# A change to a kernel

A Trainium2 kernel in raw Bass. Each change is traced through the code before it is run; then its result is given, and at the end why.

## The inputs

From the reference program:

~~~python
D_MODEL = 1024
BATCH = 1
SEQ = 512
DEPTH = 2
NORM_EPS = 1e-6
D_FF = 2816
D_MIX = D_MODEL
MLA_HEADS = 8
MLA_NOPE_DIM = 64
MLA_ROPE_DIM = 32
MLA_V_DIM = 64
MLA_QK_DIM = MLA_NOPE_DIM + MLA_ROPE_DIM
MLA_Q_RANK = 256
MLA_KV_RANK = 128
MLA_WIDTH = MLA_HEADS * MLA_V_DIM
ROPE_THETA = 10000.0
Q_BLOCK = 128
CONV_WIDTH = D_MIX // 4
CONV_KERNEL = 31
HY_WIDTH = D_MIX - MLA_WIDTH - CONV_WIDTH
HY_ORDER = 2
HY_SHORT_KERNEL = 3
HY_EMB_DIM = 33
HY_FILTER_DIM = 64
HY_FAST_DECAY_PCT = 0.3
HY_SLOW_DECAY_PCT = 1.5
HY_DECAY_TARGET = 1e-2
HY_FILTER_OUT = HY_ORDER * 2 * HY_WIDTH
IN_MLA_Q = MLA_Q_RANK
IN_MLA_KV = MLA_KV_RANK
IN_MLA_KPE = MLA_ROPE_DIM
IN_CONV = 2 * CONV_WIDTH
IN_HY = (HY_ORDER + 1) * HY_WIDTH
OFF_Q = 0
OFF_KV = OFF_Q + IN_MLA_Q
OFF_KPE = OFF_KV + IN_MLA_KV
OFF_CONV = OFF_KPE + IN_MLA_KPE
OFF_HY = OFF_CONV + IN_CONV
IN_COLS = OFF_HY + IN_HY
DEPTH_2 = 1
SSM_EXPAND = 2
SSM_D_INNER = SSM_EXPAND * D_MODEL
SSM_HEAD_DIM = 64
SSM_N_GROUPS = 4
def setup_inputs(seed=0):
    out = dict(first_inputs(seed))
    for name, value in second_inputs(seed + 1).items():
        if name != "x":
            out[name + "_2"] = value
    return out
def setup_inputs(seed=0):
    import zlib
    import numpy as np
    out = dict(_drawn_inputs(seed))
    spreads = {}
    factors = {'conv_ln_b': 3.616, 'hy_filt_freq': 5.08, 'b_gate_2': 26.432, 'conv_b_2': 8.0}
    for name, (base, spread) in spreads.items():
        noise = np.random.default_rng([zlib.crc32(name.encode()), seed]).standard_normal(out[name].shape)
        drawn = base * np.exp(spread * noise) if base else spread * noise
        out[name] = __import__('jax').numpy.asarray(drawn.astype(out[name].dtype))
    for name, factor in factors.items():
        out[name] = (out[name] * factor).astype(out[name].dtype)
    return out
~~~

## The kernel

This version passes the check below. Parts that the changes do not touch are left out, as marked.

~~~python
from contextlib import ExitStack, contextmanager
import concourse.bass as bass
from concourse import mybir
from concourse.alu_op_type import AluOpType as ALU
import numpy as np
ACT = mybir.ActivationFunctionType
F32 = mybir.dt.float32
F32R = mybir.dt.float32r
AX_X = mybir.AxisListType.X
P = 128
T = 512
D = 1024
DC = D // P
F = 2816
FC = F // P
LAYERS = 2
EPS = 1e-6
BLOCK = 8
# ... lines 19 to 21 left out
LAYER_BLOCKS = 2 * FFN_BLOCKS + IN_BLOCKS + 4 + 8
HEADS, NOPE, ROPE, V_DIM = 8, 64, 32, 64
QK = NOPE + ROPE
# ... lines 25 to 32 left out
SCORE_BANKS = (4, 5, 6)
# ... lines 34 to 47 left out
HD, GROUPS = 128, 3
RES = 4
SG, SH, CH = 4, 8, T // P
SSM_TILES = 6
SSM_ORDER = (4, 5, 0, 1, 2, 3)
SSM_TAPS = 4
SECOND_AHEAD = 1 + GROUPS + 4 * (2 * GROUPS + 1) + 3 * GROUPS + SSM_TILES
GROUP_BLOCKS = 4 + SSM_TILES + 4
# ... lines 56 to 69 stand in the diff
           "taps_magnitude": 8, "even_ready": 8, "signal_ready": 2, "signal_timed": 4, "out_spec_ready": 4,
           "norm_summed": 2, "norm_split": 11, "norm_rms": 6, "q_copied": 8, "q_roped": 8, "k_copied": 4,
# ... lines 72 to 89 left out
class Engine:
    def __init__(self, engine, passed):
        self.engine, self.passed = engine, passed
        self.sem_inc, self.dma_start, self.Fori = engine.sem_inc, engine.dma_start, engine.Fori
    def wait_ge(self, sem, value):
        self.engine.wait_ge(sem, value)
        if not isinstance(value, int):
            self.engine.sem_inc(self.passed, 1)
class Counts:
    def __init__(self, engine):
        self.engine, self.value = engine, {}
    def at(self, sem):
        base, off = self.value.get(sem.name, (0, 0))
        return base + off
    def add(self, sem, k=1):
        base, off = self.value.get(sem.name, (0, 0))
        self.value[sem.name] = (base, off + k)
        return k
    def next(self, sem, k=1):
        self.add(sem, k)
        return self.at(sem)
    @contextmanager
    def loop(self, times, steps):
        before = dict(self.value)
        with self.engine.Fori(0, times) as i:
            for name, k in steps.items():
                base, off = before.get(name, (0, 0))
                self.value[name] = (i * k + base + off, 0)
            start = dict(self.value)
            yield i
        moved = {n: self.value[n][1] - start.get(n, (0, 0))[1] for n in self.value}
        moved = {n: k for n, k in moved.items() if k}
        assert moved == steps, f"a pass moves {moved}, said {steps}"
        for name, k in steps.items():
            base, off = before.get(name, (0, 0))
            self.value[name] = (base, off + k * times)
def build(nc, io):
    ctx = ExitStack()
    with ctx:
        def sb(name, shape, dt=F32, where=ctx):
            return where.enter_context(nc.sbuf_tensor(name, shape, dt))
        def sem(name):
            return ctx.enter_context(nc.semaphore(name))
        NB = io["w"].shape[0]
# ... lines 134 to 140 stand in the diff
        w_lo = sb("w_lo", [P, 2, BLOCK * P], F32R)
        x = sb("x", [P, DC, T])
        x_hi = sb("x_hi", [P, DC, T], F32R)
        x_lo = sb("x_lo", [P, DC, T], F32R)
        square = sb("square", [P, 4, T])
        square_sum = sb("square_sum", [P, T])
        rstd = sb("rstd", [P, T])
        ones = sb("ones", [P, P])
        eps = sb("eps", [P, 1])
        gains = sb("gains", [P, 10 * DC])
# ... lines 151 to 221 left out
        value_pairs = [[scaled[:, t, :] for t in range(2)],
                       [mla_v[:, 2 * t:2 * t + 2, :].rearrange("p t n -> p (t n)") for t in range(2)]]
# ... lines 224 to 229 stand in the diff
        tri = sb("tri", [P, 2 * P], F32, two_mem)
        att_mem = ExitStack()
        dt_rows = sb("dt_rows", [SG * SH, 5, T], F32, att_mem)
        a_exp = sb("a_exp", [SG * SH, 1], F32, att_mem)
        mask = sb("mask", [P, RES, T + 2 * P], F32, att_mem)
        turn2 = sb("turn2", [P, 2, T], F32, att_mem)
        rot = sb("rot", [P, 2, T], F32, att_mem)
        att_qk = sb("att_qk", [P, 2 * GROUPS, T], F32, att_mem)
        att_vt = sb("att_vt", [P, GROUPS, T], F32, att_mem)
        att_v = sb("att_v", [P, GROUPS, T], F32, att_mem)
        soft = sb("soft", [P, 2, T + 2 * P], F32, att_mem)
        soft_t = sb("soft_t", [P, 2, T + 2 * P], F32, att_mem)
# ... lines 242 to 249 stand in the diff
        ssm_mem = ExitStack()
        sel_hi = sb("sel_hi", [P, 12 * P], F32R, ssm_mem)
# ... lines 252 to 260 left out
        xbc_pad = sb("xbc_pad", [P, 2, T + SSM_TAPS - 1], F32, ssm_mem)
# ... lines 262 to 266 left out
        ssm_hi = sb("ssm_hi", [P, 4, T], F32R, ssm_mem)
        ssm_lo = sb("ssm_lo", [P, 4, T], F32R, ssm_mem)
# ... lines 269 to 286 left out
        w_rounded, w_split, w_begun = sem("w_rounded"), sem("w_split"), sem("w_begun")
# ... lines 288 to 292 left out
        dve_step, act_step = sem("dve_step"), sem("act_step")
        x_updated, x_rounded, x_squared, x_summed, x_split = (
            sem("x_updated"), sem("x_rounded"), sem("x_squared"), sem("x_summed"), sem("x_split"))
        sum_ready, rms_ready, both_means = sem("sum_ready"), sem("rms_ready"), sem("both_means")
# ... lines 297 to 305 left out
        dt_raw, dt_magnitude, dt_log, dt_done, dt_turned = (
            sem(n) for n in ("dt_raw", "dt_magnitude", "dt_log", "dt_done", "dt_turned"))
        dt_timed = sem("dt_timed")
        qk_ready, vt_ready, v_turned, v_timed = (
            sem(n) for n in ("qk_ready", "vt_ready", "v_turned", "v_timed"))
        soft_in, soft_shifted, soft_exp, soft_ready, soft_turned, soft_copied, soft_tail = (
            sem(n) for n in ("soft_in", "soft_shifted", "soft_exp", "soft_ready", "soft_turned",
# ... lines 313 to 319 stand in the diff
        sums_ready, rows_ready, rows_rounded, rows_split, gap_ready, left_ready = (
            sem(n) for n in ("sums_ready", "rows_ready", "rows_rounded", "rows_split", "gap_ready", "left_ready"))
# ... lines 322 to 334 left out
        tile_ready, tile_free = sem("tile_ready"), sem("tile_free")
# ... lines 336 to 357 left out
        def _(sp):
            sp.dma_start(gains[:], io["gains"]).then_inc(gains_loaded, 16)
# ... lines 360 to 364 left out
            for to, name in ((ident, "ident"), (rope_cols, "rope_cols"), (positions, "positions")):
                sp.dma_start(to[:], io[name]).then_inc(consts_loaded, 16)
# ... lines 367 to 376 left out
        def _(pool):
            nc.gpsimd.memset(ones[:], 1.0).then_inc(consts_set, 1)
            nc.gpsimd.memset(eps[:], EPS).then_inc(consts_set, 1)
            def split_block(n, i, s, reuse):
                pool.wait_ge(w_loaded[s], i * 16 + 16)
                pool.sem_inc(pool_passed, 1)
                if reuse:
                    pool.wait_ge(w_begun, n)
                    pool.sem_inc(pool_passed, 1)
# ... lines 386 to 388 left out
                nc.gpsimd.tensor_tensor(w_lo[:, s % 2, :], raw[:, s, :], w_hi[:, s % 2, :].bitcast(F32),
                                        ALU.subtract).then_inc(w_split, 1)
# ... lines 391 to 401 left out
            def decay_inputs(g):
                heads = lambda v: v.rearrange("p (h n) -> p h n", h=SH)
# ... lines 404 to 409 left out
            for g in range(SG):
                end = LAYERS * LAYER_BLOCKS + SECOND_AHEAD + (3 if g else 4) + g * GROUP_BLOCKS
# ... lines 412 to 416 left out
        def _(pe):
# ... lines 418 to 422 left out
            def take():
                pe.wait_ge(w_split, c.next(w_split))
                s = slot[0]
                slot[0] ^= 1
                fresh[0] = True
                return s
            def product(out, s, t, hi, lo, start, stop):
                hi_w, lo_w = w_hi[:, s, t * P:(t + 1) * P], w_lo[:, s, t * P:(t + 1) * P]
                first = nc.tensor.matmul(out, hi_w, hi, start=start, stop=False)
                if fresh[0]:
                    first.then_inc(w_begun, 1)
# ... lines 434 to 439 stand in the diff
                    if arriving and (k == 0 or k >= arriving):
                        pe.wait_ge(x_split, c.next(x_split, 1 if k else arriving))
                    last = product(out, s, k, x_hi[:, k, :], x_lo[:, k, :], k == 0, k == DC - 1)
                return last
            def sum_squares(to=SUM_BANK):
                pe.wait_ge(x_summed, c.next(x_summed, DC))
                nc.tensor.matmul(bank[to][:], ones[:], square_sum[:], start=True, stop=True
                                 ).then_inc(sum_ready, 1)
            def down(hi, lo, pairs, wait_inputs):
# ... lines 449 to 476 left out
            def ffn():
                def two_tiles(first=False):
                    for b in range(2):
                        pe.wait_ge(pair_free, c.next(pair_free))
                        project(bank[2 * b][:], arriving=5 if first and b == 0 else 0).then_inc(gate_ready, 1)
                        project(bank[2 * b + 1][:]).then_inc(up_ready, 1)
# ... lines 483 to 653 left out
            def scores(h, t):
                n = 4 * h + t
                if n % 16 >= 3:
                    after(probs_ready, n - 2)
                nc.tensor.matmul(bank[SCORE_BANKS[n % 3]][:], mla_q[0:QK, h % 4, t * P:(t + 1) * P],
                                 mla_k[0:QK, h % 4, :], start=True, stop=True).then_inc(scores_ready, 1)
# ... lines 660 to 727 left out
            def mixer():
# ... lines 729 to 735 left out
                pe.wait_ge(tile_free, c.at(tile_free) + 4)
                signal_transposes(0)
                frequencies(0, 0)
                pe.wait_ge(tile_free, c.at(tile_free) + len(RING))
# ... lines 740 to 778 left out
                    c.add(sem_, k)
            with c.loop(LAYERS, LAYER_STEPS["pe"]):
# ... lines 781 to 817 stand in the diff
                    if r >= 2:
                        pe.wait_ge(soft_shifted, c.next(soft_shifted))
                    rows = slice(r * P, (r + 1) * P)
                    nc.tensor.matmul(bank[r % 2][:], att_qk[:, 0, rows], att_qk[:, GROUPS, :],
                                     start=True, stop=True)
                    for g in (1, 2):
                        last = nc.tensor.matmul(bank[2 + r % 2][:, (g - 1) * P:g * P], att_qk[:, g, rows],
# ... lines 825 to 841 stand in the diff
                        g, key = (0, n) if n < RES else (n - RES + 1, r)
                        last = nc.tensor.matmul(bank[7][:, r * P:(r + 1) * P], att_v[:, g, key * P:(key + 1) * P],
# ... lines 844 to 851 stand in the diff
                projected[0] += 1
                if n >= len(FILL):
                    pe.wait_ge(proj_free, n + 1 - len(FILL))
# ... lines 855 to 868 stand in the diff
                xs = xbc[:, g % 2]
                tri_on = tri[:, 0:P]
# ... lines 871 to 957 left out
                else:
                    proj_tile()
                pe.wait_ge(y_taken, c.next(y_taken))
                norm_sum_matmul(4)
# ... lines 962 to 979 stand in the diff
                        at = (what * CH + t) * SG * SH
                        last = nc.tensor.transpose(bank[0][:, at:at + SG * SH],
                                                   dt_rows[:, what, t * P:(t + 1) * P],
# ... lines 983 to 989 stand in the diff
                    ssm_group(g)
# ... lines 991 to 995 left out
                pe.wait_ge(proj_free, projected[0])
# ... lines 997 to 1002 left out
        def _(act):
# ... lines 1004 to 1006 left out
            def prepare(m, stage, wait):
# ... lines 1008 to 1010 left out
                nc.scalar.activation(x_hi[:, m, :], x[:, m, :], ACT.Copy, scale=g).then_inc(x_rounded, 1)
# ... lines 1012 to 1016 left out
            def rms():
                act.wait_ge(sum_ready, c.next(sum_ready))
                nc.scalar.activation(rstd[:], bank[SUM_BANK][:], ACT.Sqrt, bias=eps[:], scale=1.0 / D
                                     ).then_inc(rms_ready, 1)
            def hidden_tile(to):
# ... lines 1022 to 1024 left out
                nc.scalar.activation(to, hidden[:], ACT.Copy).then_inc(hidden_rounded, 1)
# ... lines 1026 to 1033 left out
            def load_filters(l):
                for to, src in ((layer_cols, io["layer_cols"][bass.ds(l, 1)].rearrange("a p n -> p (a n)")),
                                (filt_z, io["filt_z"]),
                                (filt_w, io["filt_w"][bass.ds(l, 1)].rearrange("a p n -> p (a n)"))):
                    act.dma_start(to[:], src).then_inc(filt_loaded, 16)
# ... lines 1039 to 1068 left out
            def link(ins, done=act_step):
                ins.then_inc(done, c.add(done))
                act.wait_ge(done, c.at(done))
# ... lines 1072 to 1083 left out
            def mixer(l, stage):
# ... lines 1085 to 1216 left out
                for i in range(CT):
                    act.wait_ge(norm_scaled, c.next(norm_scaled))
                    nc.scalar.activation(y[:, i, :], scaled[:, i, :], ACT.Silu,
                                         bias=layer_cols[:, LN_B + i:LN_B + i + 1]).then_inc(ln_out, 1)
# ... lines 1221 to 1231 left out
            def second_mixer():
                for to, name in ((cols2, "cols2"), (tri, "tri"), (mask, "mask"), (turn2, "turn2")):
                    act.dma_start(to[:], io[name]).then_inc(two_loaded, 16)
                act.wait_ge(x_summed, c.at(x_summed))
                for m in range(DC):
                    if m >= 4:
                        act.wait_ge(x_summed, c.next(x_summed))
                    at = 9 * DC + m
                    nc.scalar.activation(square[:, m % 4, :], x[:, m, :], ACT.Square, scale=gains[:, at:at + 1]
# ... lines 1241 to 1247 stand in the diff
                nc.scalar.activation(rstd[:], mean, ACT.Sqrt).then_inc(rms_ready, 1)
                act.wait_ge(two_loaded, c.next(two_loaded, 64))
                heads = SG * SH
                act.wait_ge(dt_raw, c.next(dt_raw))
                link(nc.scalar.activation(dt_rows[:, 1, :], dt_rows[:, 0, :], ACT.Abs))
# ... lines 1253 to 1261 stand in the diff
                    def exponentials(r):
                        act.wait_ge(soft_shifted, c.next(soft_shifted))
                        nc.scalar.activation(soft[:, r % 2, :], soft[:, r % 2, :], ACT.Exp,
                                             bias=soft_shift[:, r % 2:r % 2 + 1],
                                             accum_out=soft_sum[:, r % 2:r % 2 + 1]).then_inc(soft_exp, 1)
                    exponentials(0)
                    for r in range(RES):
                        act.wait_ge(soft_turned, c.next(soft_turned))
                        nc.scalar.activation(soft_t[:, r % 2, 0:T], bank[5][:], ACT.Copy).then_inc(soft_copied, 1)
                        act.wait_ge(soft_turned, c.next(soft_turned))
                        nc.scalar.activation(soft_t[:, r % 2, T:T + 2 * P], bank[6][:, 0:2 * P], ACT.Copy
                                             ).then_inc(soft_tail, 1)
                        if r + 1 < RES:
# ... lines 1275 to 1282 stand in the diff
                                     bank[0][:, 0:2 * CH * SG * SH], ACT.Copy).then_inc(dt_timed, 1)
                act.wait_ge(group_loaded, c.next(group_loaded, 16))
                nc.scalar.activation(ident_hi[:], ident[:], ACT.Copy).then_inc(sel_rounded, 1)
                nc.scalar.activation(after_hi[:], tri[:, P:2 * P], ACT.Copy).then_inc(sel_rounded, 1)
                nc.scalar.activation(sel_hi[:], sel[:], ACT.Copy).then_inc(sel_rounded, 1)
# ... lines 1288 to 1302 left out
                def ssm_group(g):
                    act.wait_ge(rows_ready, c.next(rows_ready))
                    nc.scalar.activation(a_rows[0:SH, :], bank[1][0:SH, :], ACT.Copy).then_inc(rows_rounded, 1)
# ... lines 1306 to 1313 left out
                    for pair in range(4):
# ... lines 1315 to 1319 left out
                        for b in range(2):
                            at, h = 2 * (pair % 2) + b, 2 * pair + b
                            for ch in range(CH):
                                rows = slice(ch * P, (ch + 1) * P)
                                last = nc.scalar.activation(reach[:, at, rows], bank[b][:, rows], ACT.Exp,
                                                            bias=a_own[:, ch, h:h + 1])
# ... lines 1326 to 1332 left out
                    else:
                        for m in range(DC):
                            act.wait_ge(att_gate_in, c.next(att_gate_in))
                            nc.scalar.activation(gate_logits(m), gate_logits(m), ACT.Sigmoid,
                                                 bias=cols2[:, SG * GROUP_COLS + 8 + m:SG * GROUP_COLS + 9 + m]
# ... lines 1338 to 1341 left out
                for m in range(DC):
                    act.wait_ge(gate_logit, c.next(gate_logit))
                    nc.scalar.activation(gate_a[:, m % 2, :], gate_a[:, m % 2, :], ACT.Sigmoid,
                                         bias=cols2[:, SG * GROUP_COLS + m:SG * GROUP_COLS + m + 1]
# ... lines 1346 to 1363 left out
        def _(dve):
# ... lines 1365 to 1367 left out
            def link(ins, done=dve_step):
                ins.then_inc(done, c.add(done))
                dve.wait_ge(done, c.at(done))
# ... lines 1371 to 1516 left out
            def mixer(stage):
# ... lines 1518 to 1708 left out
                def first_done():
                    y_update(0, 1)
                    dve.sem_inc(signal_ready, 1)
                def hyena_done():
                    y_update(1, 1)
                    dve.sem_inc(norm_in, 1)
# ... lines 1715 to 1722 left out
                dve.wait_ge(dve_step, tap_at[1])
                def branches_done():
                    y_update(1, 0)
                    dve.sem_inc(ln_in, 1)
# ... lines 1727 to 1744 left out
                remainders((4, 5))
                scale_tiles([y[:, 6 + i, :] for i in range(2)], OUT_NORM + 6, late_rms)
# ... lines 1747 to 1784 stand in the diff
                    link(nc.vector.scalar_tensor_tensor(w[:, 0:T], bank[r % 2][:], HD ** -0.5, mask[:, r, 0:T],
                                                        ALU.mult, ALU.add))
                    link(nc.vector.scalar_tensor_tensor(w[:, T:T + 2 * P], bank[2 + r % 2][:, 0:2 * P], HD ** -0.5,
                                                        mask[:, r, T:T + 2 * P], ALU.mult, ALU.add))
                    link(nc.vector.reduce_max(soft_max[:, r % 2:r % 2 + 1], w, AX_X))
                    link(nc.vector.tensor_scalar(soft_shift[:, r % 2:r % 2 + 1], soft_max[:, r % 2:r % 2 + 1],
                                                 -1.0, None, ALU.mult), soft_shifted)
                def over_sum(r):
                    dve.wait_ge(soft_exp, c.next(soft_exp))
                    link(nc.vector.reciprocal(soft_max[:, r % 2:r % 2 + 1], soft_sum[:, r % 2:r % 2 + 1]))
# ... lines 1795 to 1814 stand in the diff
                projected[0] += 1
                dve.wait_ge(proj_ready, c.next(proj_ready))
                link(nc.vector.tensor_tensor(dst, bank[FILL[n % len(FILL)]][:], rstd[:], ALU.mult), proj_free)
            def z_tile(i):
                proj_out(z_act[:, i, :])
                dve.sem_inc(z_scaled, 1)
            def conv_tile(k):
                proj_out(xbc_pad[:, k % 2, SSM_TAPS - 1:])
            def conv_taps(g, k):
                i, src = SSM_ORDER[k], xbc_pad[:, k % 2]
                out, w = xbc[:, g % 2, i, :], g * GROUP_COLS + G_CONV_W + i * SSM_TAPS
                bias = g * GROUP_COLS + G_CONV_B + i
                link(nc.vector.tensor_scalar(out, src[:, 0:T], cols2[:, w:w + 1], cols2[:, bias:bias + 1],
                                             ALU.mult, ALU.add))
                for j in range(1, SSM_TAPS):
                    link(nc.vector.scalar_tensor_tensor(out, src[:, j:j + T], cols2[:, w + j:w + j + 1], out,
                                                        ALU.mult, ALU.add),
                         conv_in if j == SSM_TAPS - 1 else dve_step)
            def gate_logits(m):
                return xbc[:, SG % 2, m, :] if m < SSM_TILES else xbc_pad[:, m % 2, SSM_TAPS - 1:]
# ... lines 1835 to 1840 stand in the diff
                    projected[0] += 1
                    dve.wait_ge(proj_ready, c.next(proj_ready))
                    if g == 0:
                        link(nc.vector.tensor_copy(ssm_sum[:, m, :], b[:]), proj_free)
                    else:
                        link(nc.vector.tensor_tensor(ssm_sum[:, m, :], ssm_sum[:, m, :], b[:], ALU.add), proj_free)
            def ssm_group(g):
                more = g + 1 < SG
                xs, at_g = xbc[:, g % 2], g * GROUP_COLS
                heads = lambda v: v.rearrange("p (h n) -> p h n", h=SH)
# ... lines 1851 to 1930 left out
                dve.sem_inc(norm_summed, 1)
# ... lines 1932 to 1944 left out
                else:
                    att_gate(6)
                    att_gate(7)
                    for m in range(DC):
                        dve.wait_ge(att_gate_open, c.next(att_gate_open))
                        link(nc.vector.tensor_tensor(att_sum[:, m, :], att_sum[:, m, :], gate_logits(m), ALU.mult))
# ... lines 1951 to 1996 stand in the diff
                    ssm_group(g)
                def gate_tile(m):
                    proj_out(gate_a[:, m % 2, :])
                    dve.sem_inc(gate_logit, 1)
                for m in range(DC):
# ... lines 2002 to 2010 left out
                    link(nc.vector.tensor_tensor(merged_lo[:, m, :], merged[:], merged_hi[:, m, :].bitcast(F32),
# ... lines 2012 to 2019 stand in the diff
            link(nc.vector.tensor_tensor(gains[:, 6 * DC:7 * DC], gains[:, 6 * DC:7 * DC], gains[:, 9 * DC:10 * DC],
# ... lines 2021 to 2047 left out
def tiles_of(w):
    k, m = w.shape
    return w.reshape(k // P, P, m // P, P).transpose(0, 2, 1, 3)
def block_of(tiles):
    tiles = list(tiles)
    tiles += [np.zeros((P, P), np.float32)] * (BLOCK - len(tiles))
    return np.stack(tiles, 1).reshape(P, BLOCK * P)
# ... lines 2055 to 2069 left out
def mixer_blocks(w_in, w_qb, w_kvb, w_out):
# ... lines 2071 to 2077 left out
    for g in range(2):
        heads = range(4 * g, 4 * g + 4)
# ... lines 2080 to 2131 left out
    return waves(even_first(np.arange(T, dtype=np.float64)), np.arange(0, T, 2, dtype=np.float64)).astype(np.float32)
def transforms():
# ... lines 2134 to 2146 stand in the diff
    wide, narrow = slice(g * T, (g + 1) * T), slice(g * P, (g + 1) * P)
    return width_blocks(w_b[:, narrow]) + width_blocks(w_c[:, narrow]) + width_blocks(w_x[:, wide])
def group_out(w_out, g):
    t = tiles_of(w_out[g * T:(g + 1) * T])
    return [block_of(t[k, m + a] for a in range(2) for k in range(4)) for m in range(0, DC, 2)]
def second_blocks(i):
# ... lines 2153 to 2162 stand in the diff
        if g:
            out += [beside[0], beside[1], ahead[0], beside[2]] + ahead[1:5] + [beside[3]] + ahead[5:]
        else:
            out += beside[0:3] + [ahead[0], beside[3]] + ahead[1:]
        beside = group_out(i["w_ssm_out_2"][0], g)
# ... lines 2168 to 2175 left out
        at = g * GROUP_COLS
# ... lines 2177 to 2210 left out
    after = np.where(tri > 0, 0.0, MASKED).astype(np.float32)
    return {"mask": mask, "turn2": turn, "sel": sel.reshape(P, 12 * P),
            "tri": np.concatenate([tri, after], 1)}
def arrange(i):
# ... lines 2215 to 2222 left out
    gains = [columns(i[n][l]) for l in range(LAYERS) for n in ("ffn1_norm", "mix_norm", "ffn2_norm")]
# ... lines 2224 to 2256 left out
~~~

## The check

Each version is built for the chip and then run in the instruction-level simulator with its race detector on. The run must end, and the outputs must be finite and agree with the reference within bounds. A version can fail by a data race, a semaphore race, a deadlock, NaN or inf, wrong values, a read of memory that it has not written, or a refusal by the build. The simulator fills memory that was never written with NaN and refuses most reads of bytes that still belong to an earlier tile.

## Change 1, to the kernel above

~~~diff
--- before.py
+++ after.py
@@ -56,14 +56,6 @@
 MASKED = -1e30
 G_CONV_W, G_CONV_B, G_SKIP, G_NORM, GROUP_COLS = np.cumsum([0, SSM_TILES * SSM_TAPS, SSM_TILES, 4, 4]).tolist()
 DT_COLS = SG * GROUP_COLS + 16
-SLOT_STEPS = {
-    "pe": {"w_split": 10, "tile_free": 9, "vt_ready": 3, "v_timed": 3, "soft_ready": 4, "soft_copied": 4,
-           "soft_tail": 4, "soft_shifted": 4, "att_split": 1, "acc_free": 8, "qk_ready": 6},
-    "act": {"v_turned": 3, "soft_shifted": 4, "soft_turned": 8, "att_mixed": 1},
-    "dve": {"acc_free": 8, "tile_free": 9, "dve_step": 18, "tile_ready": 9, "soft_in": 4,
-           "soft_shifted": 4, "soft_exp": 4, "soft_ready": 4, "att_rounded": 1, "att_split": 1,
-           "acc_ready": 8, "qk_ready": 6},
-}
 LAYER_STEPS = {
     "pe": {"pair_free": 44, "w_split": 158, "x_split": 24, "x_summed": 24, "hidden_split": 44, "tile_free":
            14, "ln_in": 1, "ln_squared": 2, "layer_loaded": 96, "filt_sine": 3, "spec_free": 4,
@@ -134,7 +126,9 @@
         bank = [ctx.enter_context(nc.psum_tensor(f"bank{i}", [P, 512], F32)) for i in range(8)]
         RING = (5, 6, 7, 0, 1, 2, 3)
         SUM_BANK = 4
-        VALUE_BANKS = (3, SUM_BANK, 5)
+        VALUE_BANKS = (6, 7, 3)
+        VALUE_TILE_BANK = 4
+        FIRST_SUM_BANKS = (3, 2)
         FILL = (5, 6, 7)
         raw = sb("raw", [P, RAW, BLOCK * P])
         w_hi = sb("w_hi", [P, 2, BLOCK * P], F32R)
@@ -224,6 +218,10 @@
         latent_hi, latent_lo = ([xs[:, k, :] for k in (4, 5, 6)] for xs in (x_hi, x_lo))
         two_mem = ExitStack()
         att_sum = sb("att_sum", [P, DC, T], F32, two_mem)
+        att_out_mem = ExitStack()
+        att_hi = sb("att_hi", [P, 4, T], F32R, att_out_mem)
+        att_lo = sb("att_lo", [P, 4, T], F32R, att_out_mem)
+        att_out_mem.close()
         ssm_sum = sb("ssm_sum", [P, DC, T], F32, two_mem)
         cols2 = sb("cols2", [P, SG * GROUP_COLS + 16 + 2], F32, two_mem)
         dt_time = sb("dt_time", [P, 2, CH, SG * SH], F32, two_mem)
@@ -242,8 +240,6 @@
         soft_max = sb("soft_max", [P, 2], F32, att_mem)
         soft_shift = sb("soft_shift", [P, 2], F32, att_mem)
         soft_sum = sb("soft_sum", [P, 2], F32, att_mem)
-        att_hi = sb("att_hi", [P, T], F32R, att_mem)
-        att_lo = sb("att_lo", [P, T], F32R, att_mem)
         mean = rot[:, 0, :]
         first_rms = sb("first_rms", [P, T], F32, att_mem)
         att_mem.close()
@@ -313,7 +309,6 @@
                              "soft_copied", "soft_tail"))
         att_mixed, att_rounded, att_split = (
             sem(n) for n in ("att_mixed", "att_rounded", "att_split"))
-        acc_ready, acc_free = sem("acc_ready"), sem("acc_free")
         proj_ready, proj_free = sem("proj_ready"), sem("proj_free")
         conv_in, conv_out, z_scaled, z_out = (
             sem(n) for n in ("conv_in", "conv_out", "z_scaled", "z_out"))
@@ -434,6 +429,10 @@
                     fresh[0] = False
                 nc.tensor.matmul(out, hi_w, lo, start=False, stop=False)
                 return nc.tensor.matmul(out, lo_w, hi, start=False, stop=stop)
+            def project_part(out, s, first, end):
+                for k in range(first, end):
+                    last = product(out, s, k, x_hi[:, k, :], x_lo[:, k, :], k == 0, k == DC - 1)
+                return last
             def project(out, arriving=0):
                 s = take()
                 for k in range(DC):
@@ -781,37 +780,26 @@
                 ffn_with_filters()
                 mixer()
                 ffn()
-            def accumulate(hi, lo, tiles):
-                per = BLOCK // tiles
-                for m in range(DC):
-                    if m % per == 0:
-                        s = take()
-                    pe.wait_ge(acc_free, c.next(acc_free))
-                    for k in range(tiles):
-                        last = product(bank[m % 4][:], s, (m % per) * tiles + k, hi[k], lo[k],
-                                       k == 0, k == tiles - 1)
-                    last.then_inc(acc_ready, 1)
-            def ring_tiles(n_tiles):
-                for n in range(n_tiles):
-                    if n == 3:
-                        pe.wait_ge(acc_free, c.at(acc_free) + 4)
-                    pe.wait_ge(tile_free, c.next(tile_free))
-                    project(bank[RING[n % len(RING)]][:]).then_inc(tile_ready, 1)
-            def value_tile(b):
-                pe.wait_ge(tile_free, c.next(tile_free))
-                pe.wait_ge(tile_free, c.at(tile_free) + len(RING) - 1)
-                project(bank[b][:]).then_inc(tile_ready, 1)
-            def attention_slot(more):
-                pe.wait_ge(tile_free, c.at(tile_free) + len(RING))
-                ring_tiles(2 * GROUPS)
-                pe.wait_ge(vt_ready, c.next(vt_ready, GROUPS))
+            def attention_slot(j):
+                more = j < 3
+                for n in range(2 * GROUPS):
+                    if n == VALUE_TILE_BANK:
+                        pe.wait_ge(vt_ready, c.next(vt_ready, GROUPS))
+                    project(bank[n][:]).then_inc(tile_ready, 1)
+                pe.wait_ge(att_split, c.next(att_split))
+                pe.wait_ge(qk_ready, c.at(qk_ready) + VALUE_BANKS[2] + 1)
                 for g in range(GROUPS):
-                    if VALUE_BANKS[g] == RING[0]:
-                        pe.wait_ge(tile_free, c.at(tile_free) + len(RING) + 1 - 2 * GROUPS)
                     for t in range(RES):
                         last = nc.tensor.transpose(bank[VALUE_BANKS[g]][:, t * P:(t + 1) * P],
                                                    att_vt[:, g, t * P:(t + 1) * P], ident[:])
                     last.then_inc(v_turned, 1)
+                def beside(n):
+                    if more:
+                        if n:
+                            pe.wait_ge(vt_ready, c.at(vt_ready) + n)
+                        project(bank[VALUE_TILE_BANK][:]).then_inc(tile_ready, 1)
+                pe.wait_ge(qk_ready, c.at(qk_ready) + VALUE_TILE_BANK + 1)
+                beside(0)
                 pe.wait_ge(v_timed, c.next(v_timed, GROUPS))
                 pe.wait_ge(qk_ready, c.next(qk_ready, 2 * GROUPS))
                 def scores(r):
@@ -825,17 +813,22 @@
                                                 att_qk[:, GROUPS + g, rows], start=True, stop=True)
                     last.then_inc(soft_in, 1)
                 scores(0)
+                scores(1)
+                if more:
+                    beside(1)
+                else:
+                    project(bank[VALUE_TILE_BANK][:]).then_inc(tile_ready, 1)
                 for r in range(RES):
-                    if r + 1 < RES:
-                        scores(r + 1)
                     pe.wait_ge(soft_ready, c.next(soft_ready))
                     for n in range(RES + 2):
                         to = bank[5][:, n * P:(n + 1) * P] if n < RES else bank[6][:, (n - RES) * P:(n - RES + 1) * P]
                         last = nc.tensor.transpose(to, soft[:, r % 2, n * P:(n + 1) * P], ident[:])
                         if n == RES - 1 or n == RES + 1:
                             last.then_inc(soft_turned, 1)
-                    if more and r < GROUPS:
-                        value_tile(SUM_BANK)
+                    if r + 2 < RES:
+                        scores(r + 2)
+                    if r == 2:
+                        beside(2)
                     pe.wait_ge(soft_copied, c.next(soft_copied))
                     pe.wait_ge(soft_tail, c.next(soft_tail))
                     for n in range(RES + 2):
@@ -844,8 +837,6 @@
                                                 soft_t[:, r % 2, n * P:(n + 1) * P], start=n == 0, stop=n == RES + 1)
                 last.then_inc(att_mixed, 1)
                 c.add(soft_shifted, 2)
-                pe.wait_ge(att_split, c.next(att_split))
-                accumulate([att_hi[:]], [att_lo[:]], 1)
             projected = [0]
             def fill_bank():
                 n = projected[0]
@@ -855,14 +846,14 @@
                 return bank[FILL[n % len(FILL)]]
             def proj_tile():
                 project(fill_bank()[:]).then_inc(proj_ready, 1)
-            def out_block(waits=0):
+            def out_block(waits=0, hi=ssm_hi, lo=ssm_lo):
                 s = take()
                 if waits:
                     pe.wait_ge(norm_split, c.next(norm_split, waits))
                 for m in range(2):
                     to = fill_bank()
                     for k in range(4):
-                        last = product(to[:], s, 4 * m + k, ssm_hi[:, k, :], ssm_lo[:, k, :], k == 0, k == 3)
+                        last = product(to[:], s, 4 * m + k, hi[:, k, :], lo[:, k, :], k == 0, k == 3)
                     last.then_inc(proj_ready, 1)
             def ssm_group(g):
                 own = slice(g * SH, (g + 1) * SH)
@@ -962,18 +953,22 @@
                 for n in range(4 if g == 0 else 5 if g + 1 < SG else 3):
                     proj_tile()
             def second_mixer():
-                pe.wait_ge(tile_free, c.next(tile_free))
-                project(bank[RING[0]][:], arriving=1).then_inc(tile_ready, 1)
-                sum_squares()
-                for b in RING[1:1 + GROUPS]:
-                    pe.wait_ge(tile_free, c.next(tile_free))
-                    project(bank[b][:]).then_inc(tile_ready, 1)
-                    if b == RING[1]:
-                        sum_squares(1)
-                with c.loop(3, SLOT_STEPS["pe"]):
-                    attention_slot(True)
-                attention_slot(False)
-                pe.wait_ge(acc_free, c.at(acc_free) + 4)
+                project(bank[5][:], arriving=1).then_inc(tile_ready, 1)
+                project(bank[6][:]).then_inc(tile_ready, 1)
+                sum_squares(FIRST_SUM_BANKS[0])
+                project(bank[7][:]).then_inc(tile_ready, 1)
+                s = take()
+                project_part(bank[VALUE_TILE_BANK][:], s, 0, 2)
+                sum_squares(FIRST_SUM_BANKS[1])
+                project_part(bank[VALUE_TILE_BANK][:], s, 2, DC).then_inc(tile_ready, 1)
+                pe.wait_ge(both_means, 1)
+                pe.wait_ge(rms_ready, 3 * LAYERS + 1)
+                for j in range(4):
+                    attention_slot(j)
+                proj_tile()
+                pe.wait_ge(att_split, c.next(att_split))
+                for m in range(0, DC, 2):
+                    out_block(hi=att_hi, lo=att_lo)
                 pe.wait_ge(dt_done, c.next(dt_done, 2))
                 for what in range(2):
                     for t in range(CH):
@@ -983,7 +978,7 @@
                                                    ident[0:SG * SH, 0:SG * SH])
                 last.then_inc(dt_turned, 1)
                 pe.wait_ge(dt_timed, c.next(dt_timed))
-                for n in range(SSM_TILES):
+                for n in range(2, SSM_TILES):
                     proj_tile()
                 pe.wait_ge(sel_rounded, c.next(sel_rounded, 3))
                 for g in range(SG):
@@ -1241,7 +1236,7 @@
                                          ).then_inc(x_squared, 1)
                 c.add(x_summed, 4)
                 act.wait_ge(sum_ready, c.next(sum_ready))
-                nc.scalar.activation(first_rms[:], bank[SUM_BANK][:], ACT.Sqrt, bias=eps[:], scale=1.0 / D
+                nc.scalar.activation(first_rms[:], bank[FIRST_SUM_BANKS[0]][:], ACT.Sqrt, bias=eps[:], scale=1.0 / D
                                      ).then_inc(rms_ready, 1)
                 act.wait_ge(both_means, 1)
                 c.add(sum_ready)
@@ -1253,9 +1248,7 @@
                 link(nc.scalar.activation(dt_rows[:, 1, :], dt_rows[:, 1, :], ACT.Exp, scale=-1.0))
                 nc.scalar.activation(a_exp[:], cols2[0:heads, DT_COLS + 1:DT_COLS + 2], ACT.Exp
                                      ).then_inc(dt_magnitude, 1)
-                act.wait_ge(dt_log, c.next(dt_log))
-                nc.scalar.activation(dt_rows[:, 3, :], dt_rows[:, 2, :], ACT.Ln).then_inc(dt_magnitude, 1)
-                with c.loop(4, SLOT_STEPS["act"]):
+                for j in range(4):
                     for g in range(GROUPS):
                         act.wait_ge(v_turned, c.next(v_turned))
                         nc.scalar.activation(att_v[:, g, :], bank[VALUE_BANKS[g]][:], ACT.Copy).then_inc(v_timed, 1)
@@ -1275,8 +1268,10 @@
                             exponentials(r + 1)
                     act.wait_ge(att_mixed, c.next(att_mixed))
                     turned = bank[7][:].rearrange("p (r i) -> p i r", r=RES)
-                    nc.scalar.activation(att_hi[:].rearrange("p (i r) -> p i r", r=RES), turned, ACT.Copy
+                    nc.scalar.activation(att_hi[:, j, :].rearrange("p (i r) -> p i r", r=RES), turned, ACT.Copy
                                          ).then_inc(att_rounded, 1)
+                act.wait_ge(dt_log, c.next(dt_log))
+                nc.scalar.activation(dt_rows[:, 3, :], dt_rows[:, 2, :], ACT.Ln).then_inc(dt_magnitude, 1)
                 act.wait_ge(dt_turned, c.next(dt_turned))
                 act.dma_start(sel[:], io["sel"]).then_inc(group_loaded, 16)
                 nc.scalar.activation(dt_time[:].rearrange("p a c h -> p (a c h)"),
@@ -1747,38 +1742,30 @@
                 remainders((6, 7))
                 c.add(norm_squared, 8)
                 absorb(stage + 1, 1.0)
-            def add_outputs(total, first=False):
-                for m in range(DC):
-                    dve.wait_ge(acc_ready, c.next(acc_ready))
-                    if first:
-                        link(nc.vector.tensor_copy(total[:, m, :], bank[m % 4][:]), acc_free)
-                    else:
-                        link(nc.vector.tensor_tensor(total[:, m, :], total[:, m, :], bank[m % 4][:], ALU.add), acc_free)
             def by_residue(v):
                 return v.rearrange("p (r i) -> p i r", r=RES)
             def by_token(v):
                 return v.rearrange("p (i r) -> p i r", r=RES)
             def value_tile(g, b):
                 dve.wait_ge(tile_ready, c.next(tile_ready))
-                link(nc.vector.tensor_tensor(by_residue(att_vt[:, g, :]), by_token(bank[b][:]), by_token(rstd[:]),
-                                             ALU.mult), tile_free)
-                dve.sem_inc(vt_ready, 1)
+                nc.vector.tensor_tensor(by_residue(att_vt[:, g, :]), by_token(bank[b][:]), by_token(rstd[:]),
+                                        ALU.mult).then_inc(vt_ready, c.add(vt_ready))
             def normalise(m):
                 at = 9 * DC + m
-                here, g = ((x[:, m, :], gains[:, at:at + 1]) if isinstance(m, int) else
-                           (x[:, bass.ds(m, 1), :].rearrange("p a n -> p (a n)"), gains[:, bass.ds(at, 1)]))
+                here, g = x[:, m, :], gains[:, at:at + 1]
                 link(nc.vector.scalar_tensor_tensor(here, here, g, first_rms[:], ALU.mult, ALU.mult))
-            def attention_slot(j, more):
-                tile_no[0] = 0
+            def attention_slot(j):
+                more = j < 3
                 for n in range(2 * GROUPS):
                     dve.wait_ge(tile_ready, c.next(tile_ready))
-                    b = bank[RING[n % len(RING)]]
+                    b = bank[n]
                     nc.vector.tensor_tensor(rot[:, 0, :], b[:], turn2[:, 0, :], ALU.mult)
                     nc.vector.tensor_tensor(rot[0:64, 1, :], b[64:P, :], turn2[64:P, 1, :], ALU.mult)
-                    link(nc.vector.tensor_tensor(rot[64:P, 1, :], b[0:64, :], turn2[0:64, 1, :], ALU.mult),
-                         tile_free)
+                    link(nc.vector.tensor_tensor(rot[64:P, 1, :], b[0:64, :], turn2[0:64, 1, :], ALU.mult))
                     link(nc.vector.tensor_tensor(by_residue(att_qk[:, n, :]), by_token(rot[:, 0, :]),
                                                  by_token(rot[:, 1, :]), ALU.add), qk_ready)
+                if more:
+                    value_tile(0, VALUE_TILE_BANK)
                 def shift(r):
                     dve.wait_ge(soft_in, c.next(soft_in))
                     w = soft[:, r % 2, :]
@@ -1795,20 +1782,25 @@
                     link(nc.vector.tensor_scalar(soft[:, r % 2, :], soft[:, r % 2, :],
                                                  soft_max[:, r % 2:r % 2 + 1], None, ALU.mult), soft_ready)
                 shift(0)
+                shift(1)
                 over_sum(0)
-                for r in range(RES):
-                    if r + 1 < RES:
-                        shift(r + 1)
-                    if r + 1 < RES:
-                        over_sum(r + 1)
-                    if more and r < GROUPS:
-                        value_tile(r, SUM_BANK)
+                over_sum(1)
+                if more:
+                    value_tile(1, VALUE_TILE_BANK)
+                shift(2)
+                over_sum(2)
+                shift(3)
+                over_sum(3)
+                if more:
+                    value_tile(2, VALUE_TILE_BANK)
+                if j == 0:
+                    link(nc.vector.reciprocal(first_rms[:], first_rms[:]))
                 normalise(2 * j)
                 normalise(2 * j + 1)
                 dve.wait_ge(att_rounded, c.next(att_rounded))
-                link(nc.vector.tensor_tensor(by_token(att_lo[:]), by_residue(bank[7][:]),
-                                             by_token(att_hi[:].bitcast(F32)), ALU.subtract), att_split)
-                add_outputs(att_sum)
+                nc.vector.tensor_tensor(by_token(att_lo[:, j, :]), by_residue(bank[7][:]),
+                                        by_token(att_hi[:, j, :].bitcast(F32)), ALU.subtract
+                                        ).then_inc(att_split, c.add(att_split))
             projected = [0]
             def proj_out(dst):
                 n = projected[0]
@@ -1835,6 +1827,11 @@
             def att_gate(m):
                 proj_out(gate_logits(m))
                 dve.sem_inc(att_gate_in, 1)
+            def att_output(m):
+                b = bank[FILL[projected[0] % len(FILL)]]
+                projected[0] += 1
+                dve.wait_ge(proj_ready, c.next(proj_ready))
+                nc.vector.tensor_copy(att_sum[:, m, :], b[:]).then_inc(proj_free, c.add(proj_free))
             def out_block(g, n):
                 for m in (2 * n, 2 * n + 1):
                     b = bank[FILL[projected[0] % len(FILL)]]
@@ -1951,46 +1948,53 @@
             def second_mixer():
                 c.add(sum_ready, 3 * LAYERS)
                 dve.wait_ge(sum_ready, c.next(sum_ready))
-                link(nc.vector.tensor_scalar(mean, bank[SUM_BANK][:], EPS / D, EPS * EPS, ALU.mult, ALU.add))
+                link(nc.vector.tensor_scalar(mean, bank[FIRST_SUM_BANKS[0]][:], EPS / D, EPS * EPS, ALU.mult, ALU.add))
                 add_squares(range(DC))
                 dve.wait_ge(sum_ready, c.next(sum_ready))
-                link(nc.vector.scalar_tensor_tensor(mean, bank[1][:], 1.0 / D, mean, ALU.mult, ALU.add), both_means)
-                dve.wait_ge(rms_ready, c.next(rms_ready))
-                link(nc.vector.reciprocal(first_rms[:], first_rms[:]))
-                dve.wait_ge(rms_ready, c.next(rms_ready))
+                link(nc.vector.scalar_tensor_tensor(mean, bank[FIRST_SUM_BANKS[1]][:], 1.0 / D, mean, ALU.mult, ALU.add), both_means)
+                dve.wait_ge(rms_ready, c.next(rms_ready, 2))
                 link(nc.vector.reciprocal(rstd[:], rstd[:]))
                 dve.wait_ge(two_loaded, c.next(two_loaded, 64))
                 heads = slice(0, SG * SH)
                 dve.wait_ge(tile_ready, c.next(tile_ready))
-                link(nc.vector.tensor_tensor(dt_rows[:, 0, :], bank[RING[0]][heads, :], rstd[heads, :], ALU.mult),
-                     tile_free)
-                link(nc.vector.tensor_scalar(dt_rows[:, 0, :], dt_rows[:, 0, :], cols2[heads, DT_COLS:DT_COLS + 1],
-                                             None, ALU.add), dt_raw)
-                for n in range(2):
-                    link(nc.vector.tensor_tensor(turn2[:, n, :], turn2[:, n, :], rstd[:], ALU.mult))
-                for g in range(GROUPS):
-                    value_tile(g, RING[1 + g])
+                link(nc.vector.tensor_tensor(dt_rows[:, 0, :], bank[5][heads, :], rstd[heads, :], ALU.mult))
+                nc.vector.tensor_scalar(dt_rows[:, 0, :], dt_rows[:, 0, :], cols2[heads, DT_COLS:DT_COLS + 1],
+                                        None, ALU.add).then_inc(dt_raw, c.add(dt_raw))
+                for g, b in enumerate((6, 7, VALUE_TILE_BANK)):
+                    value_tile(g, b)
+                nc.vector.tensor_tensor(turn2[:, 0, :], turn2[:, 0, :], rstd[:], ALU.mult)
+                link(nc.vector.tensor_tensor(turn2[:, 1, :], turn2[:, 1, :], rstd[:], ALU.mult))
+                for j in range(4):
+                    attention_slot(j)
                 e, u, log, spare = (dt_rows[:, n, :] for n in (1, 2, 3, 4))
                 dve.wait_ge(dt_magnitude, c.next(dt_magnitude))
                 link(nc.vector.tensor_scalar(u, e, 1.0, None, ALU.add), dt_log)
+                link(nc.vector.memset(xbc_pad[:, :, 0:SSM_TAPS - 1], 0.0))
+                dve.wait_ge(tile_ready, c.next(tile_ready))
+                link(nc.vector.tensor_tensor(xbc_pad[:, 0, SSM_TAPS - 1:], bank[VALUE_TILE_BANK][:], rstd[:],
+                                             ALU.mult))
+                conv_taps(0, 0)
+                conv_tile(1)
+                conv_taps(0, 1)
+                att_output(0)
                 dve.wait_ge(dt_magnitude, c.next(dt_magnitude))
                 link(nc.vector.tensor_scalar(spare, u, 1.0, None, ALU.subtract))
                 link(nc.vector.tensor_tensor(e, e, spare, ALU.subtract))
+                att_output(1)
                 link(nc.vector.reciprocal(u, u))
+                att_output(2)
                 link(nc.vector.tensor_tensor(e, e, u, ALU.mult))
                 link(nc.vector.tensor_tensor(log, log, e, ALU.add))
+                att_output(3)
                 link(nc.vector.scalar_tensor_tensor(dt_rows[:, 0, :], dt_rows[:, 0, :], 0.0, log, ALU.max, ALU.add),
                      dt_done)
                 link(nc.vector.tensor_scalar(dt_rows[:, 1, :], dt_rows[:, 0, :], a_exp[:], -1.0, ALU.mult, ALU.mult),
                      dt_done)
-                link(nc.vector.memset(att_sum[:], 0.0))
-                with c.loop(3, SLOT_STEPS["dve"]) as j:
-                    attention_slot(j, True)
-                attention_slot(3, False)
+                for m in range(4, DC):
+                    att_output(m)
                 dve.wait_ge(dt_timed, c.next(dt_timed))
                 link(nc.vector.memset(a_rows[:].bitcast(F32), 0.0))
-                link(nc.vector.memset(xbc_pad[:, :, 0:SSM_TAPS - 1], 0.0))
-                for k in range(SSM_TILES):
+                for k in range(2, SSM_TILES):
                     conv_tile(k)
                     conv_taps(0, k)
                 for g in range(SG):
@@ -2012,8 +2016,7 @@
                                                  ALU.subtract), merged_split)
                 absorb(7, 1.0)
             c.add(pair_free, 2)
-            dve.sem_inc(acc_free, 4)
-            c.add(acc_free, 4)
+            dve.sem_inc(att_split, c.add(att_split))
             dve.sem_inc(tile_free, len(RING))
             c.add(tile_free, len(RING))
             dve.wait_ge(gains_loaded, 16)
@@ -2134,13 +2137,13 @@
     even, odd = np.arange(0, T, 2, dtype=np.float64), np.arange(1, T, 2, dtype=np.float64)
     out = [waves(even + 0.5, even), waves(odd + 0.5, even), waves(even + 0.5, odd)]
     return np.stack(out, 1).astype(np.float32)
-def slot_blocks(w_qkv, w_out, j):
+def slot_blocks(w_qkv, j):
     w = w_qkv.reshape(D, 3, 12, HD)
     heads = lambda n, j: [b for g in range(GROUPS) for b in width_blocks(w[:, n, 4 * g + j])]
     ahead = heads(2, j + 1) if j + 1 < 4 else []
     if j < 0:
         return ahead
-    return heads(0, j) + heads(1, j) + ahead + [block_of(tiles_of(w_out[j * HD:(j + 1) * HD])[0])]
+    return heads(0, j) + heads(1, j) + ahead
 def z_blocks(w_z, g):
     return width_blocks(w_z[:, g * T:(g + 1) * T])
 def group_tiles(w_x, w_b, w_c, g):
@@ -2153,10 +2156,11 @@
     z, xbc, dt, qkv, gates = np.split(i["w_in_2"][0], np.cumsum([2048, 3072, 32, 4608]), 1)
     out = width_blocks(np.concatenate([dt, np.zeros((D, P - 32), np.float32)], 1))
     for j in range(-1, 4):
-        out += slot_blocks(qkv, i["w_att_out_2"][0], j)
+        out += slot_blocks(qkv, j)
     w_x, w_b, w_c = np.split(xbc, [2048, 2560], 1)
     gates = width_blocks(gates)
-    out += group_tiles(w_x, w_b, w_c, 0)
+    first = group_tiles(w_x, w_b, w_c, 0)
+    out += first[0:2] + group_out(i["w_att_out_2"][0], 0) + first[2:]
     beside = z_blocks(z, 0)
     for g in range(SG):
         ahead = group_tiles(w_x, w_b, w_c, g + 1) + z_blocks(z, g + 1) if g + 1 < SG else gates[DC:]
~~~

### Trace

1. Hunks, in order.
- `SLOT_STEPS` goes, so slots unroll.
- `VALUE_BANKS` becomes (6, 7, 3); value tiles use bank 4; the two first sums use banks 3 and 2.
- `att_hi`/`att_lo` grow to [P, 4, T] in a stack closed before `ssm_sum`; they leave `att_mem`.
- `acc_ready`/`acc_free` go.
- PE: `project_part`; a new `attention_slot` on banks 0-5 with `beside`; `out_block` takes hi/lo; a new `second_mixer`.
- ACT: first sum from bank 3, Ln after the slots, `att_hi[:, j, :]`.
- DVE: unlinked increments, a new slot order, `att_output`, the dt chain after the slots, conv tiles 0 and 1 early.
- The initial credit moves to `att_split`. Host: the output blocks move.

2. Weight stream. PE takes dt, three values, then 6+3, 6+3, 6+3, 6 blocks, then `first[0]` into bank 4 inside slot 3, `first[1]` by `proj_tile`, four output blocks, and four conv tiles. The host emits `heads(2,0)`, q, k, `ahead`, then `first[0:2] + group_out(...) + first[2:]`. Same order. Total 1+3+33+6+4 = 47; `SECOND_AHEAD` is 1+3+28+9+6 = 47. `group_out` packs tile 4a+k, and `out_block` reads `4 * m + k`; head j occupies rows j*128, matching k=j.

3. `project_part` splits one block around `sum_squares`. The weight slot is taken once, and `w_begun` fires on its first product; could Pool overwrite the slot midway? Reuse waits `w_begun` at n, so this slot is refilled only after the next block begins, behind the second part on PE. The sum is in bank 2 and the open accumulation in bank 4, so `first_mm` of one does not clear the other's bits.

4. First sums. Bank 3 is read by DVE's `mean` and ACT's `first_rms`, bank 2 by the second `mean`. PE waits `both_means` 1 and `rms_ready` 3*2+1 = 7. Seven is `first_rms` provided each layer makes three `rms` calls, which DVE's `c.add(sum_ready, 3 * LAYERS)` agrees with. DVE waits for two more, 8, before using `rstd` or overwriting `rot`, where `mean` lives. First use of bank 5 waits `x_split` for each k; banks 6, 7, 4 follow all eight splits. The readers of the preceding down products are not printed; the bank 5 access is unchanged, the others come later than every split.

5. Slot 0 banks. n=0..3 write banks 0-3, after the sum waits. n=4 writes bank 4, which held value 2: `vt_ready` 3 closes it. n=5 writes bank 5, holding dt: DVE linked that read before the value tiles. Value transposes use banks 6 and 7 (values 0, 1 read, `vt_ready` 3) and bank 3 (tile n=3 read, `qk_ready` base+3+1 = 4). `att_split` 1 comes from DVE's opening `sem_inc`.

6. Bank 4 in a slot. `beside(0)` waits qk base+5, so n=4 has been read. `beside(1)` waits vt 3+1 = 4, `beside(2)` waits 5. The next slot's n=4 waits 6. In slot 3, `first[0]` goes to bank 4 after `qk_ready` 6 more. Does value tile 0 overwrite `att_vt` under the transposes? It waits `tile_ready` from `beside(0)`, a matmul later than them; the Trainium skill's TensorE page states that MATMULs complete in program order.

7. Scores. scores(0) uses banks 0/2, scores(1) banks 1/3; bank 3's turned value is gone by `v_timed`. scores(2) comes after the r=0 transposes and waits `soft_shifted` base+1, so shift(0) has emptied 0/2. shift(2) overwrites `soft[:, 0]` only after `soft_in` 3, issued after the r=0 transposes. scores(3) is similar with base+2. PE then adds 2, four in all.

8. Deadlock question for DVE's new order. shift0, shift1, over_sum0 needs exp0, free. over_sum1 needs exp1, which ACT does after both r=0 `soft_turned`; PE needs `soft_ready` 1 and, before that, `beside(1)`, whose vt wait is met by value tile 0, ahead of shift0. Value 1 is then ready. over_sum2 needs exp2, after r=1 transposes, needing `soft_ready` 2. At r=2 PE runs `beside(2)` with value 1 done; over_sum3, then value 2. No cycle. Reused columns: `soft_max[0]`, `soft_shift[0]` are rewritten by shift(2), after over_sum(0) saw `soft_exp`.

9. Slot 1 and last. Bank 5/6 readers are covered by `soft_copied`/`soft_tail`; banks 0-3 by `soft_ready` 4, which follows every shift. Bank 7 is read by ACT, then DVE's `att_lo`, whose `att_split` goes 2, 3, 4, 5. Slot 3 waits 4; `out_block` waits 5. All balanced. `att_qk` and `att_v` are rewritten only after next-slot PE increments.

10. Unlinked DVE writes. `turn2[:, 0]` is followed by a linked `turn2[:, 1]`; VectorE is strict FIFO in the TensorE page's words, and the link waits for the later one. `att_vt` is read by PE after `vt_ready`. `dt_rows[0]` is reread by DVE after `dt_magnitude`, which ACT raises after `dt_raw`. `att_lo` goes to PE, via `att_split`. `att_sum` is consumed many linked operations later. `first_rms` is inverted in slot 0 before `normalise(0)`, linked.

11. Memory. `att_hi` + `att_lo` = 8192 + 8192 = 16384 bytes, exactly `ssm_sum` (8*512*4). `cols2` and later tensors keep their address, except `first_rms`, which stood behind the old `att_hi`/`att_lo`. `ssm_sum` is first written by group 0's output blocks, whose `proj_ready` follows the attention products. `att_mem` shrinks by 4096.

12. Early conv. `ssm_mem` reuses `att_mem`, whose start is `dt_rows`, 5*512*4 = 10240 bytes, then `a_exp`, both still live when `xbc_pad` and `xbc[:, 0, 4]`, `xbc[:, 0, 5]` are written. `sel_hi` takes 6144. An `xbc` in this stack has tile 4 at 6144+8192 = 14336 or more, past both. `xbc_pad` lies behind `sel_hi` plus nine unprinted lines; it clears `a_exp` if these hold about 4.1 KiB. Those lines are not shown, so this is not settled. `a_rows`, which could lie lower, is still cleared after `dt_timed`. The rest of `att_mem` is dead: DVE has waited slot 3's `att_rounded`, hence `att_mixed`, hence all PE and ACT reads.

13. Fill ring. PE: n=0 conv 1 (bank 5), n=1..8 outputs, n=9..12 conv. DVE: conv 1, `att_output` 0-7, conv 2-5: the same order. n=3 waits `proj_free` 1. Bank 7 at n=2 is after `att_split` 5. DVE's `dt_magnitude` wait between outputs 0 and 1 needs only ACT's Ln, which needs `dt_log`, already sent. PE waits `dt_done` after all outputs; DVE sends it before outputs 4-7, and they need only PE. `dt_log` and Ln moved together on both engines, so no cross wait.

14. Operands: `att_hi` is F32R written by ACT, `att_lo` F32R by DVE with one PSUM input; both legal. Removed names have no printed users left.

15. No fault is found. The riskiest new access is `xbc_pad` written while `dt_rows` lives; the printed offsets leave it open but favour separation. Among PSUM changes, bank 7 is the sharpest and `pe.wait_ge(att_split, ...)` closes it. The forecast is a pass.

Verdict before the run: it passes the check (chance of passing: 80 in 100).

### Result

The version passed the check. It also gave the right result on a Trainium2 chip.

## Why change 1 passed

A near version failed with a data race:

~~~text
RaceCondition: Single-core race (core 0)
WRITE(dt_rows) without proper synchronization with prior op READ(dt_rows) which is Activation instruction #757, but this WRITE is only synchronized with Activation instructions through #756.
Prior Instruction I-10745 : ACT Activation wait:S[dt_log]>=1 out=[dt.float32@dt_rows_set+1536:[[2560, 32], [1, 512]]] in=[dt.float32@dt_rows_set+1024:[[2560, 32], [1, 512]], 0, 1, 0] func=ActivationFunctionType.Ln  update:S[dt_magnitude]++1
Current Instruction I-14559 : DVE Reciprocal out=[dt.float32@dt_rows_set+1024:[[2560, 32], [1, 512]]] in=[dt.float32@dt_rows_set+1024:[[2560, 32], [1, 512]]]  update:S[dve_step]++1
~~~

From that version to this one:

~~~diff
--- before.py
+++ after.py
@@ -1978,4 +1978,5 @@
                 conv_taps(0, 1)
                 att_output(0)
+                dve.wait_ge(dt_magnitude, c.next(dt_magnitude))
                 link(nc.vector.tensor_scalar(spare, u, 1.0, None, ALU.subtract))
                 link(nc.vector.tensor_tensor(e, e, spare, ALU.subtract))
@@ -1984,5 +1985,4 @@
                 att_output(2)
                 link(nc.vector.tensor_tensor(e, e, u, ALU.mult))
-                dve.wait_ge(dt_magnitude, c.next(dt_magnitude))
                 link(nc.vector.tensor_tensor(log, log, e, ALU.add))
                 att_output(3)
~~~

Change 1 moves the dt chain behind the attention slots; as before, ACT's Ln reads a row that DVE rewrites in place. ACT waits `dt_log`, then reads `dt_rows[:, 2, :]`, which DVE calls `u`, and writes row 3. DVE later overwrites `u` in place with `link(nc.vector.reciprocal(u, u))`. Only the second `dve.wait_ge(dt_magnitude, c.next(dt_magnitude))` orders that write after the Ln; the first wait consumed the increment of the `a_exp` activation. Here the second wait stands after `att_output(0)`, ahead of the subtraction into `spare` and of the reciprocal. The subtraction into `spare` only reads `u`, so it is harmless.

The near version put that wait after `tensor_tensor(e, e, u, ALU.mult)`, just before `log` was used. That guarded the read of the Ln's result, but not the overwrite of its input. The message names the pair: Activation #757, Ln, reads `dt_rows_set+1024` (row 2, 2 × 512), and the DVE Reciprocal writes the same address, synchronised only through #756. #756 is likely the last `att_hi` copy, covered by slot 3's `att_rounded` wait.

The passing kernel before the change kept the same wait before `spare`, hence before the reciprocal. The rule comes from the message: a write must be ordered after an earlier read of the same bytes on another engine. The architecture page likewise says engines synchronise only through semaphores.

The trace in hindsight. Steps 5 to 9 closed the banks and the slot order, which carried the verdict. The risk shown by the near version was missed: step 13 tested the second `dt_magnitude` wait only as a deadlock ("needs only ACT's Ln"), and no step asked whether `reciprocal(u, u)` could overwrite the Ln's input.

Step 4 is false in "the bank 5 access is unchanged": the diff deletes `pe.wait_ge(tile_free, c.next(tile_free))` before that first product. Bank 5 and `arriving=1` stay; the wait goes.

Step 12 left the `xbc_pad`/`a_exp` overlap open on unprinted lines; the passing check shows no race there. Steps 3 and 4 also leaned on left-out lines, for slot refill, the earlier `rms_ready` count and earlier readers.

To carry over. When a computation split between two engines is moved or interleaved, check each in-place rewrite against the other engine's pending read of those bytes, as well as the wait that guards use of its result.
